# Longer front pass in the Strassen-style FFN, in-place weight sums, ordering of VectorE work behind operand splits, and reloaded q/k gains with a resized SBUF budget

A Trainium2 kernel in Tile, reviewed for correctness before it was run.

## The reference

~~~python
import math
import jax, jax.numpy as jnp
from jax import lax
import numpy as np
D_MODEL = 1024
BATCH = 1
SEQ = 1024
DEPTH = 1
D_MIX = D_MODEL
DIL_HEAD_DIM = 64
DIL_HEADS = (D_MIX // 2) // DIL_HEAD_DIM
DIL_WIDTH = DIL_HEADS * DIL_HEAD_DIM
DIL_BRANCHES = ((128, 1), (512, 4), (2048, 16))
MLA_NOPE = 128
MLA_ROPE = 64
MLA_QK_DIM = MLA_NOPE + MLA_ROPE
MLA_V_DIM = 128
MLA_HEADS = (D_MIX - DIL_WIDTH) // MLA_V_DIM
MLA_WIDTH = MLA_HEADS * MLA_V_DIM
MLA_Q_RANK = 256
MLA_KV_RANK = 128
ROPE_BASE = 10000.0
REL_BUCKETS = 32
REL_MAX_DIST = 2048
D_FF = 2816
FFN_RESID = 0.5
Q_BLOCK = 128
EPS = 1e-6
IN_COLS = 3 * DIL_WIDTH + MLA_Q_RANK + MLA_KV_RANK + MLA_ROPE
kernel_name = "hymba_dilated_mla_macaron"
def _rms(x, g):
    xf = x.astype(jnp.float32)
    y = xf * lax.rsqrt(jnp.mean(xf * xf, axis=-1, keepdims=True) + EPS)
    return (y * g.astype(jnp.float32)).astype(x.dtype)
def _swiglu(x, g, w_gate, w_up, w_down):
    h = _rms(x, g)
    return (jax.nn.silu(h @ w_gate) * (h @ w_up)) @ w_down
def _t5_bucket(dist):
    max_exact = REL_BUCKETS // 2
    d = np.maximum(dist, 1).astype(np.float32)
    large = max_exact + (np.log(d / max_exact) / np.log(REL_MAX_DIST / max_exact)
                         * (REL_BUCKETS - max_exact)).astype(np.int32)
    large = np.minimum(large, REL_BUCKETS - 1)
    return np.where(dist < max_exact, dist, large).astype(np.int32)
def _dilated_branch(q, k, v, rel_bias, window, dilation):
    B, S, H, hd = q.shape
    L = S // dilation
    W = window // dilation
    Bq = math.gcd(L, Q_BLOCK)
    nb = L // Bq
    def to_sub(t):
        return t.reshape(B, L, dilation, H, hd).transpose(0, 2, 3, 1, 4)
    qs = to_sub(q).reshape(B, dilation, H, nb, Bq, hd)
    pad = ((0, 0), (0, 0), (0, 0), (W, 0), (0, 0))
    ks = jnp.pad(to_sub(k), pad)
    vs = jnp.pad(to_sub(v), pad)
    idx = np.arange(nb)[:, None] * Bq + np.arange(Bq + W)[None, :]
    kb = ks[:, :, :, idx]
    vb = vs[:, :, :, idx]
    logits = jnp.einsum('brhnqc,brhnkc->brhnqk', qs, kb) * (hd ** -0.5)
    i = np.arange(Bq)[:, None]
    j = np.arange(Bq + W)[None, :]
    delta = i + W - j
    key_sub = idx[:, None, :] - W
    valid = (delta >= 0) & (delta <= W) & (key_sub >= 0)
    bucket = _t5_bucket(np.clip(delta, 0, None) * dilation)
    bias = jnp.take(rel_bias.astype(jnp.float32), jnp.asarray(bucket), axis=1)
    logits = logits + bias[None, None, :, None]
    logits = jnp.where(jnp.asarray(valid)[None, None, None], logits, -jnp.inf)
    lse = jax.nn.logsumexp(logits, axis=-1)
    p = jnp.exp(logits - lse[..., None])
    o = jnp.einsum('brhnqk,brhnkc->brhnqc', p, vb)
    o = o.reshape(B, dilation, H, L, hd).transpose(0, 3, 1, 2, 4).reshape(B, S, H, hd)
    lse = lse.reshape(B, dilation, H, L).transpose(0, 3, 1, 2).reshape(B, S, H)
    return o, lse
def _dilated_attention(q, k, v, q_g, k_g, rel_bias):
    B, S = q.shape[:2]
    sh = (B, S, DIL_HEADS, DIL_HEAD_DIM)
    q = _rms(q.reshape(sh).astype(jnp.float32), q_g)
    k = _rms(k.reshape(sh).astype(jnp.float32), k_g)
    v = v.reshape(sh).astype(jnp.float32)
    outs, lses = [], []
    for window, dilation in DIL_BRANCHES:
        o, lse = _dilated_branch(q, k, v, rel_bias, window, dilation)
        outs.append(o)
        lses.append(lse)
    alpha = jax.nn.softmax(jnp.stack(lses, 0), axis=0)
    o = jnp.sum(alpha[..., None] * jnp.stack(outs, 0), axis=0)
    return o.reshape(B, S, DIL_WIDTH)
def _rope(x, pos):
    dim = x.shape[-1]
    inv_freq = ROPE_BASE ** (-jnp.arange(0, dim, 2, dtype=jnp.float32) / dim)
    ang = pos[:, None] * inv_freq[None, :]
    cos = jnp.cos(ang)[None, :, None, :]
    sin = jnp.sin(ang)[None, :, None, :]
    x1, x2 = x[..., : dim // 2], x[..., dim // 2:]
    return jnp.concatenate([x1 * cos - x2 * sin, x2 * cos + x1 * sin], axis=-1)
def _mla(cq, ckv, k_pe, q_a_norm, w_q_b, kv_a_norm, w_kv_b, q_g, k_g):
    B, S = cq.shape[:2]
    H = MLA_HEADS
    pos = jnp.arange(S, dtype=jnp.float32)
    q = (_rms(cq, q_a_norm) @ w_q_b).reshape(B, S, H, MLA_QK_DIM).astype(jnp.float32)
    kv = (_rms(ckv, kv_a_norm) @ w_kv_b).reshape(B, S, H, MLA_NOPE + MLA_V_DIM).astype(jnp.float32)
    k_nope, v = kv[..., :MLA_NOPE], kv[..., MLA_NOPE:]
    k_pe = jnp.broadcast_to(k_pe.astype(jnp.float32)[:, :, None, :], (B, S, H, MLA_ROPE))
    k = jnp.concatenate([k_nope, k_pe], axis=-1)
    q = _rms(q, q_g)
    k = _rms(k, k_g)
    q = jnp.concatenate([q[..., :MLA_NOPE], _rope(q[..., MLA_NOPE:], pos)], axis=-1)
    k = jnp.concatenate([k[..., :MLA_NOPE], _rope(k[..., MLA_NOPE:], pos)], axis=-1)
    nb = S // Q_BLOCK
    qb = (q * MLA_QK_DIM ** -0.5).transpose(0, 2, 1, 3).reshape(B, H, nb, Q_BLOCK, MLA_QK_DIM)
    qb = qb.transpose(2, 0, 1, 3, 4)
    kt = k.transpose(0, 2, 1, 3)
    vt = v.transpose(0, 2, 1, 3)
    key_pos = jnp.arange(S)
    def block(args):
        q_blk, n = args
        logits = jnp.einsum('bhqc,bhkc->bhqk', q_blk, kt)
        q_pos = n * Q_BLOCK + jnp.arange(Q_BLOCK)
        mask = key_pos[None, :] <= q_pos[:, None]
        p = jax.nn.softmax(jnp.where(mask, logits, -jnp.inf), axis=-1)
        return jnp.einsum('bhqk,bhkc->bhqc', p, vt)
    o = lax.map(block, (qb, jnp.arange(nb)))
    return o.transpose(1, 0, 3, 2, 4).reshape(B, S, MLA_WIDTH)
def setup_inputs(seed: int = 0) -> dict:
    key = jax.random.key(seed)
    ks = jax.random.split(key, 24)
    f32 = jnp.float32
    def w(k, shape, fan_in):
        return jax.random.normal(k, (DEPTH,) + shape, f32) * fan_in ** -0.5
    def g(k, dim):
        return 1.0 + 0.02 * jax.random.normal(k, (DEPTH, dim), f32)
    return {
        "x": jax.random.normal(ks[0], (BATCH, SEQ, D_MODEL), f32),
        "ffn1_norm": g(ks[1], D_MODEL),
        "ffn1_w_gate": w(ks[2], (D_MODEL, D_FF), D_MODEL),
        "ffn1_w_up": w(ks[3], (D_MODEL, D_FF), D_MODEL),
        "ffn1_w_down": w(ks[4], (D_FF, D_MODEL), D_FF),
        "mix_norm": g(ks[5], D_MODEL),
        "w_in": w(ks[6], (D_MODEL, IN_COLS), D_MODEL),
        "dil_q_norm": g(ks[7], DIL_HEAD_DIM),
        "dil_k_norm": g(ks[8], DIL_HEAD_DIM),
        "rel_bias": 0.2 * jax.random.normal(ks[9], (DIL_HEADS, REL_BUCKETS), f32),
        "mla_q_a_norm": g(ks[10], MLA_Q_RANK),
        "mla_w_q_b": w(ks[11], (MLA_Q_RANK, MLA_HEADS * MLA_QK_DIM), MLA_Q_RANK),
        "mla_kv_a_norm": g(ks[12], MLA_KV_RANK),
        "mla_w_kv_b": w(ks[13], (MLA_KV_RANK, MLA_HEADS * (MLA_NOPE + MLA_V_DIM)), MLA_KV_RANK),
        "mla_q_norm": g(ks[14], MLA_QK_DIM),
        "mla_k_norm": g(ks[15], MLA_QK_DIM),
        "out_norm_dil": g(ks[16], DIL_WIDTH),
        "out_norm_mla": g(ks[17], MLA_WIDTH),
        "w_out": w(ks[18], (D_MIX, D_MODEL), D_MIX),
        "ffn2_norm": g(ks[19], D_MODEL),
        "ffn2_w_gate": w(ks[20], (D_MODEL, D_FF), D_MODEL),
        "ffn2_w_up": w(ks[21], (D_MODEL, D_FF), D_MODEL),
        "ffn2_w_down": w(ks[22], (D_FF, D_MODEL), D_FF),
    }
def reference(x, ffn1_norm, ffn1_w_gate, ffn1_w_up, ffn1_w_down, mix_norm, w_in,
              dil_q_norm, dil_k_norm, rel_bias, mla_q_a_norm, mla_w_q_b, mla_kv_a_norm,
              mla_w_kv_b, mla_q_norm, mla_k_norm, out_norm_dil, out_norm_mla, w_out,
              ffn2_norm, ffn2_w_gate, ffn2_w_up, ffn2_w_down):
    splits = np.cumsum([DIL_WIDTH, DIL_WIDTH, DIL_WIDTH, MLA_Q_RANK, MLA_KV_RANK])
    for l in range(DEPTH):
        x = x + FFN_RESID * _swiglu(x, ffn1_norm[l], ffn1_w_gate[l], ffn1_w_up[l], ffn1_w_down[l])
        h = _rms(x, mix_norm[l])
        proj = h @ w_in[l]
        q_a, k_a, v_a, cq, ckv, k_pe = jnp.split(proj, splits, axis=-1)
        o_dil = _dilated_attention(q_a, k_a, v_a, dil_q_norm[l], dil_k_norm[l], rel_bias)
        o_mla = _mla(cq, ckv, k_pe, mla_q_a_norm[l], mla_w_q_b[l], mla_kv_a_norm[l],
                     mla_w_kv_b[l], mla_q_norm[l], mla_k_norm[l])
        o = jnp.concatenate([_rms(o_dil, out_norm_dil[l]), _rms(o_mla, out_norm_mla[l])], axis=-1)
        x = x + o.astype(x.dtype) @ w_out[l]
        x = x + FFN_RESID * _swiglu(x, ffn2_norm[l], ffn2_w_gate[l], ffn2_w_up[l], ffn2_w_down[l])
    return x
_drawn_inputs = setup_inputs
def setup_inputs(seed=0):
    import zlib
    import numpy as np
    out = dict(_drawn_inputs(seed))
    spreads = {}
    factors = {'ffn1_norm': 4.865,
     'dil_q_norm': 5.832,
     'dil_k_norm': 6.389,
     'mla_q_a_norm': 5.551,
     'mla_kv_a_norm': 3.82,
     'mla_q_norm': 6.075,
     'mla_k_norm': 6.414,
     'out_norm_dil': 107.705,
     'out_norm_mla': 113.059,
     'ffn2_norm': 27.362,
     'rel_bias': 3.199}
    for name, (base, spread) in spreads.items():
        noise = np.random.default_rng([zlib.crc32(name.encode()), seed]).standard_normal(out[name].shape)
        drawn = base * np.exp(spread * noise) if base else spread * noise
        out[name] = __import__('jax').numpy.asarray(drawn.astype(out[name].dtype))
    for name, factor in factors.items():
        out[name] = (out[name] * factor).astype(out[name].dtype)
    return out
~~~

## The kernel before

This version passed the check below.

Parts that the change does not touch are left out, as marked.

~~~python
from contextlib import ExitStack
import numpy as np
import concourse.bass as bass
import concourse.tile as tile
from concourse import mybir
from concourse.masks import make_identity
from concourse._compat import with_exitstack
F32 = mybir.dt.float32
F32R = mybir.dt.float32r
AF = mybir.ActivationFunctionType
ALU = mybir.AluOpType
AX = mybir.AxisListType
PSUM = bass.MemoryType.PSUM
DRAM = bass.MemoryType.DRAM
P = 128
S = 1024
D = 1024
NT = S // P
DFF = 2816
NF = DFF // P
TAIL = 3
AHEAD2 = 3
PRELOAD = 8
EARLY = 2
PREIN = 3
AHEAD = 5
HD = 64
DH = 8
MH = 4
NOPE = 128
ROPE = 64
QK = NOPE + ROPE
EPS = 1e-6
BIG = 1.0e30
NEAR = 384
RW = 2 * NEAR
LT = 3
LV = 4
DLAG = 0.125
MEND = 1.0
WEND = 0.625
NEND = 0.5
CSTART = 0.5
EARLYH = 4
FRONT = 4
ESTEPS = 5
CEND = 4
MSTART = 6.5
def rows(ap, n):
    return bass.AP(ap.tensor, ap.offset, [[0, P], [1, n]])
@with_exitstack
def tile_layer(ctx: ExitStack, tc: tile.TileContext, x, g1n, mixn, g2n, wg1, wu1, wd1, wg2, wu2, wd2,
               w_in, dqn, dkn, rel_t, qan, wqb, kvan, wkvb, mqn, mkn, ond, onm, w_out,
               cs, onehot, mask, out):
    nc = tc.nc
    cpool = ctx.enter_context(tc.tile_pool(name="cpool", bufs=1))
    slots = ctx.enter_context(tc.tile_pool(name="slots", bufs=45))
    tpool = ctx.enter_context(tc.tile_pool(name="tpool", bufs=12))
    spool = ctx.enter_context(tc.tile_pool(name="spool", bufs=40))
    psum = ctx.enter_context(tc.tile_pool(name="psum", bufs=8, space=PSUM))
    dram = ctx.enter_context(tc.tile_pool(name="dram", bufs=1, space=DRAM))
    ident = cpool.tile([P, P], F32, name="ident")
    make_identity(nc, ident)
    neghalf = cpool.tile([P, 8], F32, name="neghalf")
    nc.gpsimd.memset(neghalf, -0.5)
    qkgain = cpool.tile([P, 2], F32, name="qkgain")
    kpss = cpool.tile([P, NT], F32, name="kpss")
    count = [0]
    def nm(s):
        count[0] += 1
        return f"{s}_{count[0]}"
    def slot(shape, dt=F32):
        return slots.tile(shape, dt, tag="slot", name=nm("slot"))
    def tmp(shape, dt=F32):
        return tpool.tile(shape, dt, tag="tmp", name=nm("tmp"))
    def small(w):
        return spool.tile([P, 8], F32, tag="small", name=nm("small"))[:, :w]
    def ps():
        return psum.tile([P, 512], F32, tag="ps", name=nm("ps"))
    def split(hi, lo, src):
        nc.scalar.activation(hi, src, AF.Copy)
        nc.vector.tensor_tensor(lo, src, hi.bitcast(F32), op=ALU.subtract)
    def load_unit(src, shape):
        cols = int(np.prod(shape))
        raw = slot([P, 1024])
        rv = raw[:, :cols]
        if len(shape) == 2:
            rv = rv.rearrange("p (a b) -> p a b", a=shape[0])
        nc.sync.dma_start(rv, src)
        hi = slot([P, 1024], F32R)
        lo = slot([P, 1024], F32R)
        split(hi[:, :cols], lo[:, :cols], raw[:, :cols])
        return hi, lo
    def products(pt, pairs, first=True):
        total = len(pairs)
        for i, ((ah, al), (bh, bl)) in enumerate(pairs):
            nc.tensor.matmul(pt, ah, bh, start=first and i == 0, stop=False, skip_group_check=not first)
            nc.tensor.matmul(pt, ah, bl, start=False, stop=False, skip_group_check=not first)
            nc.tensor.matmul(pt, al, bh, start=False, stop=i == total - 1, skip_group_check=not first)
    def cut(pair, a, b):
        return pair[0][:, a:b], pair[1][:, a:b]
    def rstd_of(ss, w, dim):
        r = small(w)
        nc.gpsimd.tensor_scalar(r, ss, 1.0 / dim, EPS, op0=ALU.mult, op1=ALU.add)
        nc.gpsimd.tensor_tensor(r, r, neghalf[:, :w], op=ALU.pow)
        return r
    def gain_row(src, cols=1024):
        g = slot([P, 1024])
        nc.sync.dma_start(g[:, :cols], rows(src, cols))
        return g
    later = []
    def defer(steps, fn):
        later.append([steps, fn])
    def tick():
        for e in later:
# ... lines 116 to 121 left out
    class Narrow:
# ... lines 123 to 127 left out
        def put(self, kh, t, pt):
            s = slot([P, 2, 4, P], F32R)
            self.t[(kh, t)] = s
            split(s[:, 0], s[:, 1], pt.rearrange("p (a b) -> p a b", a=4))
    def to_features(hT, kh, t, y):
        pt = ps()
        for j in range(4):
            nc.tensor.transpose(pt[:, j * P:(j + 1) * P], y[:, j * P:(j + 1) * P], ident)
        hT.put(kh, t, pt)
    def norm_rows(xt, g=None, both=False):
        ss2 = small(2)
        y = slot([P, 1024])
        for h in range(2):
            sl = slice(h * 512, (h + 1) * 512)
            if both and h:
                nc.vector.tensor_tensor_reduce(out=y[:, sl], in0=xt[:, sl], in1=xt[:, sl], op0=ALU.mult, op1=ALU.add,
                                               scale=1.0, scalar=0.0, accum_out=ss2[:, h:h + 1])
            else:
                nc.scalar.activation(y[:, sl], xt[:, sl], AF.Square, accum_out=ss2[:, h:h + 1])
        ss = small(1)
        nc.gpsimd.tensor_tensor(ss, ss2[:, 0:1], ss2[:, 1:2], op=ALU.add)
        r = rstd_of(ss, 1, D)
        for h in range(2):
            sl = slice(h * 512, (h + 1) * 512)
            if g is None:
                nc.vector.tensor_scalar(y[:, sl], xt[:, sl], r, None, op0=ALU.mult)
            else:
                nc.vector.scalar_tensor_tensor(y[:, sl], xt[:, sl], r, g[:, sl], op0=ALU.mult, op1=ALU.mult)
        return y
    class Block:
        def __init__(self):
            self.t = [[None, None], [None, None]]
        def put(self, k, src, gain=None):
            if self.t[0][k // 2] is None:
                for hl in range(2):
                    self.t[hl][k // 2] = slot([P, 2, 512], F32R)
            hi, lo = (self.t[hl][k // 2][:, k % 2, :] for hl in range(2))
            if gain is None:
                split(hi, lo, src)
            else:
                nc.scalar.activation(hi, src, AF.Copy, scale=gain)
                nc.vector.scalar_tensor_tensor(lo, src, gain, hi.bitcast(F32), op0=ALU.mult, op1=ALU.subtract)
        def hi_lo(self, k):
            return tuple(self.t[hl][k // 2][:, k % 2, :] for hl in range(2))
    def ffn(rows_in, ys, gain, wg, wu, wd, act_d, xsrc, done, lead, aside=iter(())):
        y = {}
        def bank(th, k):
            pt = ps()
            for i in range(4):
                nc.tensor.transpose(pt[:, i * P:(i + 1) * P], y[4 * th + i][:, k * P:(k + 1) * P], ident)
            return pt
        B11, B21, B22, T1, T2, T3, T4 = (Block() for _ in range(7))
# ... lines 180 to 182 left out
        def plain(of, k, pt, kf):
            if k % 2 == 0:
                of.append(slot([P, 2, 512]))
            nc.scalar.activation(of[-1][:, k % 2, :], pt, AF.Copy, scale=column(kf))
        def half(of, k):
            return of[k // 2][:, k % 2, :]
        def second_half():
# ... lines 190 to 195 left out
            for k in range(4):
                hi, lo = B11.hi_lo(k)
                t1.append(tmp([P, 512]))
                nc.vector.tensor_tensor(t1[k], hi.bitcast(F32), lo.bitcast(F32), op=ALU.add)
                nc.vector.tensor_tensor(t1[k], half(b12, k), t1[k], op=ALU.subtract)
                T1.put(k, t1[k])
                B22.put(k, banks[k], column(4 + k))
                t = half(b12, k)
                nc.vector.scalar_tensor_tensor(t, banks[k], column(4 + k), t, op0=ALU.mult, op1=ALU.subtract)
                nc.vector.scalar_tensor_tensor(t1[k], banks[k], column(4 + k), t1[k], op0=ALU.mult, op1=ALU.subtract)
                yield
            for k in range(4):
# ... lines 208 to 212 left out
            for k in range(4):
                t = half(w21, k)
                nc.vector.tensor_tensor(t, t, t1[k], op=ALU.subtract)
                T4.put(k, t)
            yield
        def raw_of(src):
            r = slot([P, 1024])
            nc.sync.dma_start(r, src)
            return r
        PAIRS = range(NF // 2)
        order = [(c + i, m, w) for c in range(0, FRONT, 2) for w in ("M11", "M12") for i in range(2) for m in "gu"]
        for c in PAIRS:
            if c >= FRONT:
                order += [(c, "g", w) for w in ("M11", "M12")]
            if c > 0:
                order += [(c - 1, "u", w) for w in ("S4", "M22")]
            order += [(c, "g", w) for w in ("S1", "S3", "S2")]
            if c >= FRONT:
                order += [(c, "u", w) for w in ("M11", "M12")]
            order += [(c, "g", w) for w in ("S4", "M22")]
            order += [(c, "u", w) for w in ("S1", "S3", "S2")]
        order += [(NF // 2 - 1, "u", w) for w in ("S4", "M22")]
        units = [(True, c, m) for c in range(FRONT) for m in "gu"] + [(False, c, m) for c in PAIRS for m in "gu"]
        raws, sums_, ready = {}, {}, {}
        made, loaded = [0], [0]
        def load_units(n):
            while loaded[0] < min(n, len(units)):
                front, c, nme = u = units[loaded[0]]
                raws[u] = [raw_of((wg if nme == "g" else wu)[2 * c + j]) for j in range(1 if front else 2)]
                loaded[0] += 1
        def make(c, nme, which):
            front = c < FRONT and which in ("M11", "M12")
            u = (front, c, nme)
            load_units(units.index(u) + (3 if front else 2))
            f1, f2 = raws[u][0], raws[u][-1]
            m = {"M11": f1[:, :512], "M12": f1[:, 512:], "M21": f2[:, :512], "M22": f2[:, 512:]}
            need = {"S1": ("M21", "M22", ALU.add), "S2": ("S1", "M11", ALU.subtract),
                    "S3": ("M11", "M21", ALU.subtract), "S4": ("M12", "S2", ALU.subtract)}
            if which in need:
                a_, b_, op = need[which]
                src = tmp([P, 512])
                nc.vector.tensor_tensor(src, sums_[a_] if a_ in sums_ else m[a_], sums_[b_] if b_ in sums_ else m[b_],
                                        op=op)
                if which in ("S1", "S2"):
                    sums_[which] = src
            else:
                src = m[which]
            s = slot([P, 2, 512], F32R)
            split(s[:, 0, :], s[:, 1, :], src)
            ready[(c, nme, which)] = (s[:, 0, :], s[:, 1, :])
            if which == "M22" or (front and which == "M12"):
                del raws[u]
        used = [0]
        def prepare(n):
            while made[0] < min(used[0] + n, len(order)):
                make(*order[made[0]])
                made[0] += 1
        def product(pt, c, nme, which, blk, first=True, ahead=AHEAD):
            assert order[used[0]] == (c, nme, which)
            prepare(ahead + 1)
            used[0] += 1
            w = ready.pop((c, nme, which))
            products(pt, [(cut(w, k * P, (k + 1) * P), blk.hi_lo(k)) for k in range(4)], first)
        acts = {}
        def finish(f, th, gate, up):
            c, j = f // 2, f % 2
            if c not in acts:
                acts[c] = {}
            two = acts[c]
            key = "diagonal" if j == th else "other"
            if c < FRONT and j == th == 0:
                early = tmp([P, 512])
                nc.vector.tensor_tensor(early, gate, up, op=ALU.mult)
                nc.gpsimd.dma_start(act_d[0, c], early)
                return
            if key not in two:
                two[key] = [slot([P, 2, 512]), 0]
            nc.vector.tensor_tensor(two[key][0][:, th if j == th else j, :], gate, up, op=ALU.mult)
            two[key][1] += 1
            if key == "diagonal" and c < FRONT:
                nc.gpsimd.dma_start(two[key][0][:, 0, :], act_d[0, c])
                nc.gpsimd.dma_start(act_d[3, c], two[key][0][:, 1, :])
                two[key][1] = 2
            elif key == "diagonal" and two[key][1] == 2:
                nc.gpsimd.dma_start(act_d[0:4:3, c].rearrange("s p t -> p s t"), two[key][0])
            if len(two) == 2 and two["diagonal"][1] + two["other"][1] == 4:
                (a11, a22), (a21, a12) = ([two[x][0][:, i, :] for i in range(2)] for x in ("diagonal", "other"))
                nc.gpsimd.dma_start(act_d[1, c], a12)
                s12, s43 = slot([P, 2, 512]), slot([P, 2, 512])
                nc.vector.tensor_tensor(s12[:, 0, :], a21, a22, op=ALU.add)
                nc.vector.tensor_tensor(s12[:, 1, :], s12[:, 0, :], a11, op=ALU.subtract)
                nc.vector.tensor_tensor(s43[:, 1, :], a11, a21, op=ALU.subtract)
                nc.vector.tensor_tensor(s43[:, 0, :], a12, s12[:, 1, :], op=ALU.subtract)
                nc.gpsimd.dma_start(act_d[4:6, c].rearrange("s p t -> p s t"), s12)
                nc.gpsimd.dma_start(act_d[2:7:4, c].rearrange("s p t -> p s t"), s43)
                del acts[c]
        def front(two, hook):
            A, keep = {}, {}
            for n, (c, m) in enumerate((c, m) for c in two for m in "gu"):
                if m == "g":
                    keep[c] = slot([P, 2, 512])
                A[c, m] = ps()
                product(A[c, m], c, m, "M11", B11, ahead=0)
                nc.scalar.activation(keep[c][:, "gu".index(m), :], A[c, m], AF.Copy)
                if m == "u":
                    nc.gpsimd.dma_start(p1_d[c], keep.pop(c))
                hook(n)
            for n, (c, m) in enumerate((c, m) for c in two for m in "gu"):
                product(A[c, m], c, m, "M12", B21, first=False, ahead=0)
                if m == "u":
                    sg = tmp([P, 512])
                    nc.scalar.activation(sg, A[c, "g"], AF.Silu)
                    finish(2 * c, 0, sg, A[c, "u"])
                hook(4 + n)
        gcol = small(8)
        for t in range(4):
            rows_in(t)
        nc.sync.dma_start(gcol, gain)
        load_units(1)
        for t in range(4, 6):
            rows_in(t)
        load_units(2)
        for t in range(6, 8):
            rows_in(t)
        load_units(4)
        for t in range(4 + lead):
            y[t] = ys(t)
        prepare(1)
        for k in range(4):
            B11.put(k, bank(0, k), column(k))
        prepare(2)
        banks = [bank(0, 4 + k) for k in range(4)]
        for k in range(4):
            B21.put(k, banks[k], column(4 + k))
        sums = second_half()
        def hook(n):
            if n == 0:
                prepare(3)
                for t in range(4 + lead, 6):
                    y[t] = ys(t)
                prepare(4)
                for t in range(6, 8):
                    y[t] = ys(t)
                prepare(5)
                for k in range(4):
                    plain(w21, k, banks[k], 4 + k)
            else:
                prepare(5)
            if n in (4, 6):
                next(sums)
        def hook_later(n):
            prepare(5)
            next(sums, None)
        for c in range(0, FRONT, 2):
            front((c, c + 1), hook if c == 0 else hook_later)
        for _ in sums:
            pass
        y.clear()
        KD = NF // 2
        KP = (KD + 1) // 2
        blocks = {}
        loads = [(b, m) for b in ("B11", "B12", "B22", "B21") for m in range(KP)]
        def load_down(name, m):
            j, dh = (int(x) - 1 for x in name[1:])
            f = 4 * m + j
            n = min(2, KD - 2 * m)
            t = slot([P, 2, 512])
            nc.sync.dma_start(t[:, :n, :], wd[f:f + 2 * n - 1:2, :, dh * 512:(dh + 1) * 512].rearrange("k p c -> p k c"))
            blocks.setdefault(name, {})[m] = t
        index = {"P1": 0, "P2": 1, "P3": 2, "P4": 3, "P5": 4, "P6": 5, "P7": 6}
        ORDER = ("P1", "P5", "P6", "P3", "P7", "P2", "P4")
        OPENS = ("P1", "P5", "P2")
        ADDS = {"P1": (0, 0), "P5": (1, 1), "P6": (0, 1), "P3": (0, 1), "P7": (1, 1), "P2": (0, 0), "P4": (1, 0)}
# ... lines 386 to 390 left out
        def operand(p, k):
            ar = tmp([P, 512])
            nc.sync.dma_start(ar, act_d[index[p], k])
            a, w = slot([P, 2, 512], F32R), slot([P, 2, 512], F32R)
            made = {"P5": ("B11", "B12", "B11"), "P6": ("B11", "B22", "B11"), "P7": ("B12", "B22", "B12"),
                    "P4": ("B21", "B21", "B11")}
            if p in made:
                o, b1, b2 = (weight(x, k) for x in made[p])
                nc.vector.tensor_tensor(o, b1, b2, op=ALU.subtract)
            src = weight({"P1": "B11", "P5": "B11", "P6": "B11", "P3": "B22", "P7": "B12", "P2": "B21", "P4": "B21"}[p], k)
            split(a[:, 0, :], a[:, 1, :], ar)
            split(w[:, 0, :], w[:, 1, :], src)
            if k % 2 == 1 or k == KD - 1:
                for name in {"P7": ["B12", "B22"], "P4": ["B21", "B11"]}.get(p, []):
                    blocks[name].pop(k // 2)
            return a, w
        def fetch(n):
            while len(put) < min(taken[0] + n, len(steps)):
                put.append(steps[len(put)])
                ready_d.append(operand(*put[-1]))
        def tiles(banks, p, k, i, st):
            a, w = st
            ah, al = a[:, 0, i * P:(i + 1) * P], a[:, 1, i * P:(i + 1) * P]
            first = p in OPENS
            nc.tensor.matmul(banks[i], ah, w[:, 0, :], start=first and k == 0, stop=False, skip_group_check=not first)
            nc.tensor.matmul(banks[i], ah, w[:, 1, :], start=False, stop=False, skip_group_check=not first)
            nc.tensor.matmul(banks[i], al, w[:, 0, :], start=False, stop=k == KD - 1, skip_group_check=not first)
        def gather(p, pt, i):
            th, dh = ADDS[p]
            xv = xt[4 * th + i][:, dh * 512:(dh + 1) * 512]
            nc.vector.scalar_tensor_tensor(xv, pt, 0.5, xv, op0=ALU.mult, op1=ALU.add)
        def down():
            sets = [None, None]
            for n, p in enumerate(ORDER):
                if p in OPENS:
                    sets[n % 2] = [ps() for _ in range(4)]
                banks = sets[n % 2]
                tail = TAIL if p == "P4" else 0
                for k in range(KD - tail):
                    fetch(AHEAD2 + 1)
# ... lines 431 to 433 left out
                        tiles(banks, p, k, i, st)
                    if k % 2 == 0 and loads:
                        load_down(*loads.pop(0))
                    if p in ("P1", "P5") and k in (2, 4, 6, 8):
                        t = (0 if p == "P1" else 4) + k // 2 - 1
                        xt[t] = raw_of(xsrc[t * P:(t + 1) * P, :])
                    if p == "P4":
                        tick()
                        if k < 4:
                            done(k, xt.pop(k))
                    yield
                for i in range(4):
                    for j in range(tail):
                        tiles(banks, p, KD - tail + j, i, ready_d[j])
                    gather(p, banks[i], i)
                    if tail:
                        tick()
                        done(4 + i, xt.pop(4 + i))
        def start(c, nme):
            A, Bk = ps(), ps()
            product(A, c, nme, "M11", B11)
            product(Bk, c, nme, "M12", B21)
            q = tmp([P, 512])
            nc.scalar.activation(q, A, AF.Copy)
            nc.vector.tensor_tensor(q, q, Bk, op=ALU.add)
            return A, q
        def middle(c, nme, A):
            Dk, E = ps(), ps()
            product(Dk, c, nme, "S1", T1)
            product(E, c, nme, "S3", T3)
            if c < FRONT:
                A, kept = ps(), tmp([P, 512])
                nc.gpsimd.dma_start(kept, p1_d[c, :, "gu".index(nme), :])
            product(A, c, nme, "S2", T2, first=c < FRONT)
            a, q = tmp([P, 512]), tmp([P, 512])
            if c < FRONT:
                nc.vector.tensor_tensor(a, kept, A, op=ALU.add)
            else:
                nc.scalar.activation(a, A, AF.Copy)
            nc.vector.tensor_tensor(q, a, E, op=ALU.add)
            nc.vector.tensor_tensor(q, q, Dk, op=ALU.add)
            return Dk, E, a, q
        def close(c, nme, Dk, E, a, between):
            product(Dk, c, nme, "S4", B22, first=False)
            q = tmp([P, 512])
            nc.vector.tensor_tensor(q, a, Dk, op=ALU.add)
            between(q)
            product(E, c, nme, "M22", T4, first=False)
            nc.vector.tensor_tensor(a, a, E, op=ALU.add)
            return q, a
        def silu(q):
            nc.scalar.activation(q, q, AF.Silu)
        def close_up(c, Dk, E, a, g12, g21):
            _, q = close(c, "u", Dk, E, a, lambda q: finish(2 * c, 1, g12, q))
            finish(2 * c + 1, 0, g21, q)
        late = None
        for c in PAIRS:
            if c in (4, 6):
                next(aside, None)
            A = Au = None
            if c >= FRONT:
                A, g11 = start(c, "g")
                silu(g11)
            if late:
                close_up(*late)
            Dk, E, a, g22 = middle(c, "g", A)
            silu(g22)
            if c >= FRONT:
                Au, u11 = start(c, "u")
                finish(2 * c, 0, g11, u11)
            if c == NF // 2 - 1:
                B11.t = B21.t = None
                for _ in range(2):
                    load_down(*loads.pop(0))
            g12, g21 = close(c, "g", Dk, E, a, silu)
            silu(g21)
            if c == KD - 1:
                fetch(2)
                for _ in range(PRELOAD - 2):
                    load_down(*loads.pop(0))
            Du, Eu, au, u22 = middle(c, "u", Au)
            finish(2 * c + 1, 1, g22, u22)
            late = (c, Du, Eu, au, g12, g21)
        steps_down = down()
        for _ in range(EARLY):
            next(steps_down)
        close_up(*late)
        for blk in (B22, T1, T2, T3, T4):
            blk.t = None
        for _ in steps_down:
            pass
    bd = dram.tile([DH, P, 2, 256], F32, name="toeplitz")
    brd = dram.tile([DH, RW], F32, name="bias_rows")
    def rel_bias_rows():
        oh = [slot([P, RW // 2]) for _ in range(2)]
        br = [slot([P, RW // 2]) for _ in range(2)]
        rt = small(8)
        nc.gpsimd.memset(rt[:33, :], 1.0)
        nc.sync.dma_start(rt[:32, :], rel_t)
        w = RW // 2
        for c in range(2):
            nc.sync.dma_start(oh[c][:33, :], onehot[:, c * w:(c + 1) * w])
        for p0 in (0, HD):
            nc.sync.dma_start(qkgain[p0:p0 + HD, 0:1], dqn[:, None])
            nc.sync.dma_start(qkgain[p0:p0 + HD, 1:2], dkn[:, None])
        yield
        for c in range(2):
            for j in range(2):
                pt = ps()
                sl = slice(j * w // 2, (j + 1) * w // 2)
                nc.tensor.matmul(pt[:8, :w // 2], rt[:33, :8], oh[c][:33, sl], start=True, stop=True)
                nc.vector.tensor_copy(br[c][:8, sl], pt[:8, :w // 2])
            nc.gpsimd.dma_start(brd[:, c * w:(c + 1) * w], br[c][:8, :])
        for i in range(2):
            nc.gpsimd.dma_start(bd[:, :, i, :], bass.AP(brd.tensor, brd.offset + i * NEAR + 127,
                                                        [[RW, DH], [-1, P], [1, 256]]))
        nc.vector.tensor_scalar(qkgain[:, 0:1], qkgain[:, 0:1], -HD ** -0.5, None, op0=ALU.mult)
        yield
    def columns(src, col, width):
        return [load_unit(src[2 * u * P:(2 * u + 2) * P, col:col + width].rearrange("(a p) c -> p a c", p=P),
                          [2, width]) for u in range(4)]
    act_d = dram.tile([7, NF // 2, P, 512], F32, name="act")
    xd = dram.tile([S, D], F32, name="x_mid")
    p1_d = dram.tile([FRONT, P, 2, 512], F32, name="p1")
    x0 = {}
    def load_rows(t):
        x0[t] = slot([P, 1024])
        nc.sync.dma_start(x0[t], x[t * P:(t + 1) * P, :])
    mT = Narrow()
    gm = [None]
    nxt = []
    def mid(t, xt):
        if t == 0:
            gm[0] = gain_row(mixn)
        if t == PREIN:
            nxt.append(columns(w_in, 1536, 448))
        y = norm_rows(xt, gm[0])
        def turn():
            for h in range(2):
                to_features(mT, h, t, y[:, h * 512:(h + 1) * 512])
            nc.gpsimd.dma_start(xd[t * P:(t + 1) * P, :], xt)
        defer(2 if t < 4 else 4, turn)
    ffn(load_rows, lambda t: norm_rows(x0.pop(t), both=t < 4), g1n, wg1, wu1, wd1, act_d, x, mid, 0, rel_bias_rows())
    def project(hT, ws, width, sink, ahead, last):
# ... lines 578 to 589 left out
    def sink_copy(dst, width):
        def f(t, pt):
            if t % 2 == 0:
                dst.append(slot([P, 2, 512]))
            nc.vector.tensor_copy(dst[-1][:, t % 2, :width], pt[:, :width])
        return f
    def sink_qk(dst, gcol):
        ys = []
        def f(t, pt):
            if t == 0:
                dst.extend(slot([P, 1024]) for _ in range(4))
            sq = tmp([P, 512])
            nc.scalar.activation(sq, pt, AF.Square)
            ss = small(8)
            nc.vector.reduce_sum(ss, sq.rearrange("p (h c) -> p h c", h=DH), axis=AX.X)
            r = rstd_of(ss, 8, HD)
            nc.vector.tensor_tensor(sq.rearrange("p (h c) -> p h c", h=DH), pt.rearrange("p (h c) -> p h c", h=DH),
                                    r[:, :, None].to_broadcast([P, DH, HD]), op=ALU.mult)
            ys.append(sq)
            if t % 4 == 3:
                four, th = ys[-4:], t // 4
                def turn():
                    for j in range(4):
                        tp = ps()
                        for i in range(4):
                            nc.tensor.transpose(tp[:, i * P:(i + 1) * P], four[i][:, j * P:(j + 1) * P], ident)
                        nc.scalar.activation(dst[j][:, th * 512:(th + 1) * 512], tp, AF.Copy,
                                             scale=qkgain[:, gcol:gcol + 1])
                defer(2, turn)
        return f
    gc = []
    def norm_c():
        gc.append(tmp([P, 512]))
        nc.sync.dma_start(gc[0][:, 0:256], rows(qan, 256))
        nc.sync.dma_start(gc[0][:, 256:384], rows(kvan, 128))
        yield
        for th in range(2):
            ssq, ssk, w = small(4), small(4), tmp([P, 512])
            for i in range(4):
                c = cr[(4 * th + i) // 2][:, i % 2, :]
# ... lines 630 to 643 left out
    vd = dram.tile([2, NT, P, 256], F32, name="v_mid")
    def sink_v(t, pt):
        for g in range(2):
            if t % 4 == 0:
                va[g].append(slot([P, 4, 256]))
            nc.vector.tensor_copy(va[g][t // 4][:, t % 4, :], pt[:, g * 256:(g + 1) * 256])
            if t % 4 == 3:
                nc.gpsimd.dma_start(vd[g, t - 3:t + 1].rearrange("t p c -> p t c"), va[g][t // 4])
    class Pair:
        def __init__(self, head, far, j):
            self.head, self.far, self.j = head, far, j
            self.nbs = [1 if far or j == 0 else 2, 2]
        def s(self):
            w = slot([P, 2, 512])
# ... lines 658 to 752 left out
    od = dram.tile([NT, P, 512], F32, name="o_far")
    sd = dram.tile([NT, P, DH, 2], F32, name="stats_far")
# ... lines 755 to 773 left out
    def prep_dilated(h, eng, queue):
# ... lines 775 to 802 left out
        def scores(far, j, e):
# ... lines 804 to 808 left out
            return [(qs[:, qt * P:(qt + 1) * P], b[:, k0:k0 + 256]) for b in (k1, k2)]
        def add(far):
            return bias[h // 2][:, h % 2, int(far), :]
        def values(far, j, e, before):
# ... lines 813 to 846 left out
    mla = {}
    def four_turns(src, rows_, hi, lo):
        tp = ps()
        for i in range(4):
# ... lines 851 to 911 left out
    def mla_head(h):
# ... lines 913 to 916 left out
        def scores(qt, half, w):
            q_, k_ = slice(qt * P, (qt + 1) * P), slice(half * 512, half * 512 + w)
            return [(qn[0][:, q_], kn[0][:, k_]), (qn[0][:, q_], kn[1][:, k_]), (qn[1][:, q_], kn[0][:, k_]),
                    (qs[:, q_], k1[:, k_]), (qs[:, q_], k2[:, k_])]
        def add(qt, half, w):
            return mla["causal"][:, 1024 - w:] if half == qt // 4 else mla["causal"][:, :w]
        def dst(qt):
# ... lines 924 to 1075 left out
    for h, j in order:
        at.append(at[-1] + (1.5 if h < DH else 0.6 * (j + 1)))
    class Job:
        def __init__(self, gen, steps, start, end):
# ... lines 1080 to 1088 left out
    jobs = [Job(prep_dilated(h, nc.gpsimd, nc.gpsimd), 8, h - 1, h - DLAG) for h in range(EARLYH, DH)]
    jobs.append(Job(prep_c(), 18, CSTART, CEND))
    jobs.append(Job(prep_mla(), 75, MSTART, DH + MH - MEND))
    jobs.append(Job(merge_weights(), 5, DH, DH + 1))
    jobs.append(Job(merge(range(NT)), 12, DH + 1, DH + 3))
    jobs.append(Job(prep_out(0), 10, DH + MH - 1, DH + MH - WEND))
    jobs.append(Job(norm_dilated(), 8, DH + MH - 1, DH + MH - NEND))
    made = []
    def behind(i, part):
# ... lines 1098 to 1100 left out
    for i in range(n + LV):
        if i < n:
            h, j = order[i]
            behind(i, 0)
            made.append(Pair(heads[h], j >= 4, j % 4) if h < DH else Item(heads[h], j))
            made[i].s()
        if LT <= i < n + LT:
# ... lines 1108 to 1111 left out
        if i >= LV:
            made[i - LV].v()
            made[i - LV] = None
            h, j = order[i - LV]
            if h == DH + MH - 1:
                defer(1, lambda j=j: leave(j))
# ... lines 1118 to 1125 left out
    x2 = dram.tile([S, D], F32, name="x_mid2")
# ... lines 1127 to 1131 left out
    def fin(t, xt):
        nc.sync.dma_start(out[t * P:(t + 1) * P, :], xt)
    ffn(lambda t: None, last_rows, g2n, wg2, wu2, wd2, act_d, x2, fin, 2)
    flush()
# ... lines 1136 to 1160 left out
    return a.reshape(NT, 32, 4, -1).transpose(0, 2, 1, 3).reshape(S, -1)
def unmixed(a):
    return a.reshape(NT, 4, 32, -1).transpose(0, 2, 1, 3).reshape(S, -1)
_OUTS = [((1, S, D), 'float32')]
def kernel(**inputs):
    import concourse.bacc as _bacc
    import concourse.tile as _tile
    from concourse import mybir as _mybir
    from concourse.bass_utils import run_bass_kernel_spmd as _run
    w = {k: np.asarray(v)[0] if k not in ("rel_bias",) else np.asarray(v) for k, v in inputs.items()}
    def stationary(a):
        return a.reshape(8, P, NF, P).transpose(2, 1, 0, 3)
    def by_partition(a):
        return a.reshape(8, P).T
    def down(a):
        return a.reshape(NF, P, D)
    cs, onehot, mask = _constants()
    ops = [("x", mixed(w["x"])), ("g1n", by_partition(w["ffn1_norm"])), ("mixn", w["mix_norm"]), ("g2n", by_partition(w["ffn2_norm"])),
           ("wg1", stationary(w["ffn1_w_gate"])), ("wu1", stationary(w["ffn1_w_up"])), ("wd1", down(w["ffn1_w_down"])),
           ("wg2", stationary(w["ffn2_w_gate"])), ("wu2", stationary(w["ffn2_w_up"])), ("wd2", down(w["ffn2_w_down"])),
           ("w_in", w["w_in"]), ("dqn", w["dil_q_norm"]), ("dkn", w["dil_k_norm"]), ("rel_t", w["rel_bias"].T),
           ("qan", w["mla_q_a_norm"]), ("wqb", w["mla_w_q_b"]), ("kvan", w["mla_kv_a_norm"]), ("wkvb", w["mla_w_kv_b"]),
           ("mqn", w["mla_q_norm"]), ("mkn", w["mla_k_norm"]), ("ond", w["out_norm_dil"]), ("onm", w["out_norm_mla"]),
           ("w_out", w["w_out"]), ("cs", cs), ("onehot", onehot), ("mask", mask)]
    nc = _bacc.Bacc("TRN2", target_bir_lowering=False, num_devices=1)
    arrays, args = {}, []
    for name, a in ops:
        a = np.ascontiguousarray(a)
        arrays[f"in_{name}_dram"] = a
        args.append(nc.dram_tensor(f"in_{name}_dram", a.shape, _mybir.dt.from_np(a.dtype), kind="ExternalInput").ap())
    args.append(nc.dram_tensor("out_0_dram", (S, D), _mybir.dt.float32, kind="ExternalOutput").ap())
    with _tile.TileContext(nc, schedule_with_timeline_sim=True) as tc:
        tile_layer(tc, *args)
    r = _run(nc, [arrays], core_ids=[0])
    return unmixed(np.asarray(r.results[0]["out_0_dram"])).reshape(1, S, D)
~~~

## The change

The change raises the number of column pairs whose M11 and M12 products run early from four to six. It forms the weight combinations S1 to S4 in place, in the raw weight tiles and one temporary. VectorE post-processing is queued behind the operand splits of the next three products, so TensorE does not wait for weights. The q/k gains are loaded once at the start with a broadcast source, and half of the DMA scratch is given back to pay for two more slots.

~~~diff
--- before.py
+++ after.py
@@ -41,9 +41,10 @@
 WEND = 0.625
 NEND = 0.5
 CSTART = 0.5
 EARLYH = 4
-FRONT = 4
+LEAD = 3
+FRONT = 6
 ESTEPS = 5
 CEND = 4
 MSTART = 6.5
 def rows(ap, n):
@@ -53,9 +54,9 @@
                w_in, dqn, dkn, rel_t, qan, wqb, kvan, wkvb, mqn, mkn, ond, onm, w_out,
                cs, onehot, mask, out):
     nc = tc.nc
     cpool = ctx.enter_context(tc.tile_pool(name="cpool", bufs=1))
-    slots = ctx.enter_context(tc.tile_pool(name="slots", bufs=45))
+    slots = ctx.enter_context(tc.tile_pool(name="slots", bufs=47))
     tpool = ctx.enter_context(tc.tile_pool(name="tpool", bufs=12))
     spool = ctx.enter_context(tc.tile_pool(name="spool", bufs=40))
     psum = ctx.enter_context(tc.tile_pool(name="psum", bufs=8, space=PSUM))
     dram = ctx.enter_context(tc.tile_pool(name="dram", bufs=1, space=DRAM))
@@ -64,8 +65,11 @@
     neghalf = cpool.tile([P, 8], F32, name="neghalf")
     nc.gpsimd.memset(neghalf, -0.5)
     qkgain = cpool.tile([P, 2], F32, name="qkgain")
     kpss = cpool.tile([P, NT], F32, name="kpss")
+    for i, src in enumerate((dqn, dkn)):
+        nc.gpsimd.dma_start(qkgain[:, i:i + 1], bass.AP(src.tensor, src.offset, [[0, 2], [1, HD], [1, 1]]))
+    nc.vector.tensor_scalar(qkgain[:, 0:1], qkgain[:, 0:1], -HD ** -0.5, None, op0=ALU.mult)
     count = [0]
     def nm(s):
         count[0] += 1
         return f"{s}_{count[0]}"
@@ -78,9 +82,9 @@
     def ps():
         return psum.tile([P, 512], F32, tag="ps", name=nm("ps"))
     def split(hi, lo, src):
         nc.scalar.activation(hi, src, AF.Copy)
-        nc.vector.tensor_tensor(lo, src, hi.bitcast(F32), op=ALU.subtract)
+        return nc.vector.tensor_tensor(lo, src, hi.bitcast(F32), op=ALU.subtract)
     def load_unit(src, shape):
         cols = int(np.prod(shape))
         raw = slot([P, 1024])
         rv = raw[:, :cols]
@@ -249,21 +253,24 @@
             need = {"S1": ("M21", "M22", ALU.add), "S2": ("S1", "M11", ALU.subtract),
                     "S3": ("M11", "M21", ALU.subtract), "S4": ("M12", "S2", ALU.subtract)}
             if which in need:
                 a_, b_, op = need[which]
-                src = tmp([P, 512])
-                nc.vector.tensor_tensor(src, sums_[a_] if a_ in sums_ else m[a_], sums_[b_] if b_ in sums_ else m[b_],
-                                        op=op)
-                if which in ("S1", "S2"):
-                    sums_[which] = src
+                if which == "S1":
+                    sums_["S1"] = tmp([P, 512])
+                s1 = sums_["S1"]
+                src = {"S1": s1, "S3": m["M21"], "S2": s1, "S4": m["M12"]}[which]
+                nc.vector.tensor_tensor(src, s1 if a_ == "S1" else m[a_], s1 if b_ == "S2" else m[b_], op=op)
             else:
                 src = m[which]
             s = slot([P, 2, 512], F32R)
-            split(s[:, 0, :], s[:, 1, :], src)
+            lows.append(split(s[:, 0, :], s[:, 1, :], src))
             ready[(c, nme, which)] = (s[:, 0, :], s[:, 1, :])
             if which == "M22" or (front and which == "M12"):
                 del raws[u]
-        used = [0]
+        used, lows = [0], []
+        def behind_operands():
+            prepare(LEAD)
+            return tc.issue_after(lows[min(used[0] + LEAD, len(order)) - 1].ins)
         def prepare(n):
             while made[0] < min(used[0] + n, len(order)):
                 make(*order[made[0]])
                 made[0] += 1
@@ -321,9 +328,10 @@
                 product(A[c, m], c, m, "M12", B21, first=False, ahead=0)
                 if m == "u":
                     sg = tmp([P, 512])
                     nc.scalar.activation(sg, A[c, "g"], AF.Silu)
-                    finish(2 * c, 0, sg, A[c, "u"])
+                    with behind_operands():
+                        finish(2 * c, 0, sg, A[c, "u"])
                 hook(4 + n)
         gcol = small(8)
         for t in range(4):
             rows_in(t)
@@ -454,9 +462,10 @@
             product(A, c, nme, "M11", B11)
             product(Bk, c, nme, "M12", B21)
             q = tmp([P, 512])
             nc.scalar.activation(q, A, AF.Copy)
-            nc.vector.tensor_tensor(q, q, Bk, op=ALU.add)
+            with behind_operands():
+                nc.vector.tensor_tensor(q, q, Bk, op=ALU.add)
             return A, q
         def middle(c, nme, A):
             Dk, E = ps(), ps()
             product(Dk, c, nme, "S1", T1)
@@ -465,22 +474,25 @@
                 A, kept = ps(), tmp([P, 512])
                 nc.gpsimd.dma_start(kept, p1_d[c, :, "gu".index(nme), :])
             product(A, c, nme, "S2", T2, first=c < FRONT)
             a, q = tmp([P, 512]), tmp([P, 512])
-            if c < FRONT:
-                nc.vector.tensor_tensor(a, kept, A, op=ALU.add)
-            else:
+            if c >= FRONT:
                 nc.scalar.activation(a, A, AF.Copy)
-            nc.vector.tensor_tensor(q, a, E, op=ALU.add)
-            nc.vector.tensor_tensor(q, q, Dk, op=ALU.add)
+            with behind_operands():
+                if c < FRONT:
+                    nc.vector.tensor_tensor(a, kept, A, op=ALU.add)
+                nc.vector.tensor_tensor(q, a, E, op=ALU.add)
+                nc.vector.tensor_tensor(q, q, Dk, op=ALU.add)
             return Dk, E, a, q
         def close(c, nme, Dk, E, a, between):
             product(Dk, c, nme, "S4", B22, first=False)
             q = tmp([P, 512])
-            nc.vector.tensor_tensor(q, a, Dk, op=ALU.add)
+            with behind_operands():
+                nc.vector.tensor_tensor(q, a, Dk, op=ALU.add)
             between(q)
             product(E, c, nme, "M22", T4, first=False)
-            nc.vector.tensor_tensor(a, a, E, op=ALU.add)
+            with behind_operands():
+                nc.vector.tensor_tensor(a, a, E, op=ALU.add)
             return q, a
         def silu(q):
             nc.scalar.activation(q, q, AF.Silu)
         def close_up(c, Dk, E, a, g12, g21):
@@ -532,11 +544,8 @@
         nc.sync.dma_start(rt[:32, :], rel_t)
         w = RW // 2
         for c in range(2):
             nc.sync.dma_start(oh[c][:33, :], onehot[:, c * w:(c + 1) * w])
-        for p0 in (0, HD):
-            nc.sync.dma_start(qkgain[p0:p0 + HD, 0:1], dqn[:, None])
-            nc.sync.dma_start(qkgain[p0:p0 + HD, 1:2], dkn[:, None])
         yield
         for c in range(2):
             for j in range(2):
                 pt = ps()
@@ -546,9 +555,8 @@
             nc.gpsimd.dma_start(brd[:, c * w:(c + 1) * w], br[c][:8, :])
         for i in range(2):
             nc.gpsimd.dma_start(bd[:, :, i, :], bass.AP(brd.tensor, brd.offset + i * NEAR + 127,
                                                         [[RW, DH], [-1, P], [1, 256]]))
-        nc.vector.tensor_scalar(qkgain[:, 0:1], qkgain[:, 0:1], -HD ** -0.5, None, op0=ALU.mult)
         yield
     def columns(src, col, width):
         return [load_unit(src[2 * u * P:(2 * u + 2) * P, col:col + width].rearrange("(a p) c -> p a c", p=P),
                           [2, width]) for u in range(4)]
@@ -1181,9 +1189,9 @@
            ("w_in", w["w_in"]), ("dqn", w["dil_q_norm"]), ("dkn", w["dil_k_norm"]), ("rel_t", w["rel_bias"].T),
            ("qan", w["mla_q_a_norm"]), ("wqb", w["mla_w_q_b"]), ("kvan", w["mla_kv_a_norm"]), ("wkvb", w["mla_w_kv_b"]),
            ("mqn", w["mla_q_norm"]), ("mkn", w["mla_k_norm"]), ("ond", w["out_norm_dil"]), ("onm", w["out_norm_mla"]),
            ("w_out", w["w_out"]), ("cs", cs), ("onehot", onehot), ("mask", mask)]
-    nc = _bacc.Bacc("TRN2", target_bir_lowering=False, num_devices=1)
+    nc = _bacc.Bacc("TRN2", target_bir_lowering=False, num_devices=1, dynamic_dma_scratch_size=8192)
     arrays, args = {}, []
     for name, a in ops:
         a = np.ascontiguousarray(a)
         arrays[f"in_{name}_dram"] = a
~~~

## The check

The check is the build for the chip, then a run in the instruction-level simulator with its race detector on. The run must end, and the outputs must be finite and agree with the reference within bounds. The ways it can end:

A. it passes
B. a data race: two accesses to the same memory (SBUF, PSUM or DRAM) that nothing orders, a PSUM bank conflict among them
C. a semaphore race: a wait that different increments can meet, or an increment or clear that is not ordered with a wait and can change what the wait sees
D. deadlock or hang: instructions wait on each other for ever, whether the build finds the cycle, the simulator stops, or the run times out
E. NaN or inf turns up in an output or on the way
F. wrong values: finite, but they differ from the reference by more than the check allows
G. a read of memory that was never written or still holds another tile's data, or an access out of bounds
H. the build refuses the kernel: no space, an operand or instruction that the hardware rules do not allow, or a check of the builder such as low-precision accumulation
I. the chip stops the program with an error

## The review, before the run

**SBUF space.** The slots take 47 × 4096 = 192512 bytes per partition and `tmp` takes 12 × 2048 = 24576. `small` takes 40 × 32 = 1280, and the visible constants about 608. The sum is 218976. The Trainium skill's SBUF page gives 224 KiB active less a 16 KiB descriptor scratch. With `dynamic_dma_scratch_size=8192` the limit becomes 221184, which leaves 2208 bytes. The old version had the same margin, because two slots are exactly 8192 bytes.

**Smaller scratch.** The largest visible gpsimd DMA is the Toeplitz copy of 8 × 128 rows, so 1024 descriptors. On eight engines that is 128 each, about 2 KiB of descriptors at 16 bytes. The `vd` stores need 512 each. Both fit, but the hidden queues cannot be counted.

**In-place sums.** `order` gives each (c, m) the sequence S1, S3, S2, S4, M22.
- S1 reads M21 and M22 before S3 overwrites M21. Nothing reads M21 after that.
- S2 overwrites `s1` after S1 has been split; the tile dependency covers ScalarE's read.
- S4 overwrites M12. For `c >= FRONT` the plain M12 operand is ordered earlier. For `c < FRONT` the front pass used a separate `(True, c, m)` raw.
- `sums_["S1"]` is shared by g and u, but g's S4 always precedes u's S1, and u's S4 precedes the next g's S1.

Fewer `tmp` tiles are live than before.

**`issue_after` edges.** Until `order` runs out, every hook, and every `product` after the first, leaves at least four operands made ahead, so `prepare(LEAD)` inside `behind_operands` makes nothing new. The index `min(used[0] + LEAD, len(order)) - 1` stays inside `lows`, also after the last product. The target is always earlier in code order, on VectorE, so no edge closes a cycle by itself. It is a NoSync edge between instructions of one engine and removes no data wait.

**FRONT = 6.** `order`, `units`, `p1_d`, `front` and `finish` all follow the constant. Six is even and below eleven. `hook_later` uses `next(sums, None)`, so the extra calls are harmless.
- Slots in the third front: 28 for the seven blocks, up to 7 raws after the change to two-slot units, 5 ready operands and 2 `keep` tiles. That is 42 of 47.
- The second front now starts with only one-slot raws ahead, so its pressure falls at the start.
- Pairs 4 and 5 take the path that pairs 0 to 3 already took, including the reload of `act_d[0, c]` and `p1_d`. These are tracked DRAM tiles.

**PSUM.** A front holds four banks and `second_half` up to four more. The third front adds no overlap. The start and accumulate flags are unchanged.

**q/k gains.** The scaling by `-HD ** -0.5` moved and still happens once. `qkgain` is a tracked tile, so the VectorE scaling waits for the DMA, and ScalarE's later `scale=` reads wait for both.

The least trusted line is `bass.AP(src.tensor, src.offset, [[0, 2], [1, HD], [1, 1]])` copied into `qkgain[:, i:i + 1]`. The source has shape [2, 64, 1] and the destination [128, 1]. The intended result is right: partition 64a + b receives element b. Equal shapes are apparently not required, since `raw_of` already copies a [128, 8, 128] weight block into a [128, 1024] tile.

If the builder splits the destination's partition axis to match, a later dimension would step whole partitions. The skill's DMA page says the DGE mis-addresses that. Kept as 128 partitions in dim 0, it is sound. A simulator using flat indexing would give the right values either way.

**Numerics.** The products and hi/lo splits are the same. Pairs 4 and 5 only change where P1 is added.

Chances: A 79%, B 2%, C 1%, D 5%, E 1%, F 2%, G 4%, H 5%, I 1%.

Forecast: A

## The result

The version passed the check. It also gave the right result on a Trainium2 chip.

## Which parts matter

Each of these was run through the same check:

- the change without its part at lines 536 to 1185 (from `for p0 in (0, HD):`) of the kernel before: was refused by the build ("ValueError: Not enough space for pool "tpool" with 24 kb per partition, max_allocated=0 in MemoryType.SB. There was 19.25 kb per partition left /   Pool allocated at kernel.py:59 /   line 1205, in kernel: tile_layer(tc, *args)")

## Why

**Space.** This is the one place where a run decides. The change without its part at lines 536 to 1185, which holds `dynamic_dma_scratch_size=8192`, was refused: "Not enough space for pool "tpool" with 24 kb per partition" and "There was 19.25 kb per partition left". The count agrees to within 0.2 KiB. 208 KiB usable, less 47 slots of 4 KiB, leaves 20 KiB. The message's 19.25 KiB means that 0.75 KiB more was already taken, of which the visible `cpool` tiles account for about 0.6 KiB. Halving the 16 KiB scratch gives 27.25 KiB. `tpool` takes 24 KiB and `spool` 40 × 32 bytes, or 1.25 KiB, so about 2 KiB remains. One more slot (4 KiB) would not fit.

That run was refused for space, so it shows nothing of how the rest of the left-out part would run. In particular it kept the old gain loads and a second scaling, and neither was run in the simulator.

**q/k gains.** `nc.vector.tensor_scalar(qkgain[:, 0:1], qkgain[:, 0:1], -HD ** -0.5, None, op0=ALU.mult)` must run once. The change adds it at the top and removes it from `rel_bias_rows`. Had the old scaling stayed without the old loads, the factor would be 1/64 instead of -1/8, giving finite wrong logits (not run). The tracked tile `qkgain` orders DMA, then scaling, then the `scale=qkgain[:, gcol:gcol + 1]` reads.

**In-place sums.** `order` gives S1, S3, S2, S4, M22 for each pair and matrix. S1 reads M21 before S3 writes over it. S2 then writes over `s1`, and the tracked read in `split` holds that write back. S4 writes over M12. For `c >= FRONT` plain M12 is made earlier; for smaller `c` the front pass has its own raw under `(True, c, m)`. An S3 written over M21 before S1 had read it would corrupt M21 for S1 with no race to report (not run).

The single `sums_["S1"]` is safe because each S4 precedes the next S1: `(c - 1, "u", "S4")` comes before `(c, "g", "S1")`, and `(c, "g", "S4")` before `(c, "u", "S1")`.

**Queueing edges.** `lows` grows once per `make`, so `lows[i]` belongs to `order[i]`. Until `order` runs out, with the default `ahead`, `prepare(ahead + 1)` brings the lead to six and `used[0] += 1` leaves five. In `front`, the preceding hook's `prepare(5)` leaves four after the product. Both exceed `LEAD = 3`, so `prepare(LEAD)` makes nothing new. The target is therefore already traced when the block opens, the edge points back in code order on one engine, and it cannot close a cycle by itself. Without the `min(..., len(order))`, the last products would index past the list (not run).

**FRONT = 6.** `p1_d`, `order`, `units` and `finish` all use the constant. It must stay even, because `range(0, FRONT, 2)` calls `front((c, c + 1), ...)`; an odd value would take pair FRONT into the front pass as well, for which `p1_d` has no row and `units` no front raw, and `order` would list that pair's M11 and M12 twice (not run).

**Not settled.** Some slot users are in left-out lines, so the true peak is not counted here; that 47 slots are enough rests on the clean build and run. No run isolates FRONT, the edges or the in-place sums. Whether 46 or 45 slots would also do is unknown.

## On a chip

The version also gave the right result on a Trainium2 chip, so little is left open. A halved scratch still means less room for descriptors on the gpsimd queue, and the Trainium skill's page "Debugging Trainium Hangs" lists too many descriptors for the carveout as a cause of hangs. The chip result shows only that this kernel's DMAs fit in that run.

## The review in hindsight

The forecast was right, and its space count is the part that a further run bears on: 192512 + 24576 + 1280 plus constants, against a limit that rises to 221184 with the smaller scratch. The left-out run supports the model: it was 4.75 KiB short of `tpool`'s 24 KiB, which the 8 KiB of scratch covers together with `spool`'s 1.25 KiB. The review counted "about 608" bytes for the visible constants. The message implies that 768 bytes were taken besides the slots, because 208 − 188 − 19.25 leaves 0.75 KiB, so the margin is nearer 2 KiB than "2208 bytes".

The line it trusted least, the broadcast source of shape [2, 64, 1] for `qkgain`, turned out harmless. It built, passed the simulator and gave the right result on the chip, where a mis-addressed gain would be expected to show. The doubt was reasonable, because the destination `qkgain[:, i:i + 1]` keeps all 128 partitions in dim 0 but the source shape differs.

The argument on `issue_after` was sound and rested on a count: operands made ahead of use exceed `LEAD`.

## What to carry to other kernels

When a change adds buffers, add up every pool per partition and find what pays for them; here two slots of 4 KiB fit only because 8 KiB of DMA scratch was given back, and the build refused the kernel without it. When temporaries become in-place updates, walk the order in which the values are made and check that every other reader of the overwritten operand's old value comes first. When an ordering edge is added, check by count that its target has already been traced, so that it points back in code order.
